# A change to a kernel

A Trainium2 kernel in Tile for eight cores. Each change is traced through the code before it is run; then its result is given, and at the end why.

## The inputs

From the reference program:

~~~python
D_MODEL = 2048
BATCH = 1
SEQ = 256
DEPTH = 1
CTX_LEN = 256
GRID_W = 64
Q_BLOCK = 128
ROPE_THETA = 10000.0
EPS = 1e-6
ADA_CHUNKS = 6
A_HEADS = 16
A_KV_HEADS = 4
A_HEAD_DIM = 128
B_HEADS = 8
B_HEAD_DIM = 64
B_V_DIM = 2 * B_HEAD_DIM
A_Q = A_HEADS * A_HEAD_DIM
A_KV = A_KV_HEADS * A_HEAD_DIM
B_QK = B_HEADS * 2 * B_HEAD_DIM
B_V = B_HEADS * B_V_DIM
KV_WIDTH = 2 * A_KV + B_QK + B_V
IN_WIDTH = KV_WIDTH + A_Q + B_QK + 2 * D_MODEL
D_FF = -(-8 * D_MODEL // (3 * 256)) * 256
kernel_name = "hybrid_gqa_diffattn_prefix_dit_block"
_drawn_inputs = setup_float32
def setup_float32(seed: int = 0) -> dict:
    key = jax.random.key(0)
    ks = jax.random.split(key, 24)
    f32 = jnp.float32
    L = DEPTH
    def w(k, shape, fan_in, s=1.0):
        return jax.random.normal(k, shape, f32) * (s * fan_in ** -0.5)
    def gain(k, shape):
        return 1.0 + 0.05 * jax.random.normal(k, shape, f32)
    return {
        'x': jax.random.normal(ks[0], (BATCH, SEQ, D_MODEL), f32),
        'c': jax.random.normal(ks[1], (BATCH, D_MODEL), f32),
        'ctx': jax.random.normal(ks[2], (BATCH, CTX_LEN, D_MODEL), f32),
        'c_ctx': jax.random.normal(ks[3], (D_MODEL,), f32),
        'w_ada': w(ks[4], (L, D_MODEL, ADA_CHUNKS * D_MODEL), D_MODEL, 0.5),
        'b_ada': 0.02 * jax.random.normal(ks[5], (L, ADA_CHUNKS * D_MODEL), f32),
        'norm1_g': gain(ks[6], (L, D_MODEL)),
        'w_in': w(ks[7], (L, D_MODEL, IN_WIDTH), D_MODEL),
        'q_norm_a': gain(ks[8], (L, A_HEAD_DIM)),
        'k_norm_a': gain(ks[9], (L, A_HEAD_DIM)),
        'q_norm_b': gain(ks[10], (L, B_HEAD_DIM)),
        'k_norm_b': gain(ks[11], (L, B_HEAD_DIM)),
        'lam_q1': 0.1 * jax.random.normal(ks[12], (L, B_HEAD_DIM), f32),
        'lam_k1': 0.1 * jax.random.normal(ks[13], (L, B_HEAD_DIM), f32),
        'lam_q2': 0.1 * jax.random.normal(ks[14], (L, B_HEAD_DIM), f32),
        'lam_k2': 0.1 * jax.random.normal(ks[15], (L, B_HEAD_DIM), f32),
        'subln_g': gain(ks[16], (L, B_V_DIM)),
        'w_br_a': w(ks[17], (L, A_Q, D_MODEL), A_Q),
        'w_br_b': w(ks[18], (L, B_V, D_MODEL), B_V),
        'w_out': w(ks[19], (L, D_MODEL, D_MODEL), D_MODEL),
        'norm2_g': gain(ks[20], (L, D_MODEL)),
        'w_ff_gate': w(ks[21], (L, D_MODEL, D_FF), D_MODEL),
        'w_ff_up': w(ks[22], (L, D_MODEL, D_FF), D_MODEL),
        'w_ff_down': w(ks[23], (L, D_FF, D_MODEL), D_FF),
    }
def setup_float32(seed=0):
    import zlib
    import numpy as np
    out = dict(_drawn_inputs(seed))
    spreads = {}
    factors = {'norm1_g': 8.0,
     'q_norm_a': 8.0,
     'k_norm_a': 8.0,
     'q_norm_b': 8.0,
     'k_norm_b': 8.0,
     'lam_q1': 8.0,
     'lam_k1': 4.166,
     'lam_q2': 64.0,
     'lam_k2': 8.0,
     'subln_g': 7.505,
     'norm2_g': 3.681}
    for name, (base, spread) in spreads.items():
        noise = np.random.default_rng([zlib.crc32(name.encode()), seed]).standard_normal(out[name].shape)
        drawn = base * np.exp(spread * noise) if base else spread * noise
        out[name] = __import__('jax').numpy.asarray(drawn.astype(out[name].dtype))
    for name, factor in factors.items():
        out[name] = (out[name] * factor).astype(out[name].dtype)
    return out
def setup_inputs():
    return {k: jnp.asarray(v).astype(jnp.bfloat16) for k, v in setup_float32(0).items()}
~~~

## The kernel

This version passes the check below. Parts that the changes do not touch are left out, as marked.

~~~python
import math
import numpy as np
import ml_dtypes
import concourse.bass as bass
from concourse import mybir
BF = mybir.dt.bfloat16
F32 = mybir.dt.float32
F16 = mybir.dt.float16
AF = mybir.ActivationFunctionType
ALU = mybir.AluOpType
AX = mybir.AxisListType
C8 = ("core_a", "core_b", "hbm")
EPS = 1e-6
GROUPS = [list(range(8))]
LIMIT = 4
def input_shard_spec():
    return {
# ... lines 18 to 23 left out
        "w_ff_down": (None, C8, None),
    }
def _rope_tables():
    def ang(hd):
        nf = hd // 4
        freqs = (10000.0 ** (-np.arange(nf, dtype=np.float32) / nf)).astype(np.float32)
        row = np.repeat(np.arange(4, dtype=np.float32), 64)
        col = np.tile(np.arange(64, dtype=np.float32), 4)
        return np.concatenate([row[:, None] * freqs, col[:, None] * freqs], axis=-1)
    a, b = ang(128), ang(64)
    t = np.concatenate([np.cos(a), np.sin(a), np.cos(b), np.sin(b)], axis=-1).astype(np.float32)
    return np.ascontiguousarray(t.reshape(2, 128, 192).transpose(1, 0, 2))
def kernel(tc, ins, outs):
    nc = tc.nc
    V, A, P, T, S = nc.vector, nc.scalar, nc.gpsimd, nc.tensor, nc.sync
    SYNC = mybir.DependencyInfo(mybir.DependencyClass.Sync, mybir.DependencyReason.DATA)
    NOSYNC = mybir.DependencyInfo(mybir.DependencyClass.NoSync, mybir.DependencyReason.DATA)
    hist = []
    def wd(dst, src):
        d = S.dma_start(out=dst, in_=src)
        if len(hist) >= 8:
            tc.add_manual_dep(d.ins, hist[-LIMIT].ins.name, SYNC, reason="bound the loads in flight")
        hist.append(d)
        return d
# ... lines 48 to 53 stand in the diff
         tc.sbuf_pool(name="tmp", bufs=2) as tmp, \
         tc.psum_pool(name="ps", bufs=4) as psp, \
         tc.psum_pool(name="pp", bufs=4) as ppp:
        def bank(name="pb"):
            return psp.tile([128, 512], F32, tag="b", name=name)
        def bankp(name="pp"):
            return ppp.tile([128, 512], F32, tag="p", name=name)
        def bankb(name="pbb"):
            return psp.tile([128, 1024], BF, tag="b", name=name)
        def bankbp(name="ppb"):
            return ppp.tile([128, 1024], BF, tag="p", name=name)
        def bankh(name="pbh"):
            return psp.tile([128, 1024], F16, tag="b", name=name)
# ... lines 67 to 74 stand in the diff
        hT = hbuf[:, 0:4096].bitcast(F16).rearrange("p (k n) -> p k n", k=16)
# ... lines 76 to 85 stand in the diff
                send(*a, **k)(block_collective=block)
            sv = cst.tile([128, 128], BF, name="sv")
            tgb = cst.tile([128, 1024], F32, name="tgb")
            xc = tgb[:, 0:512].bitcast(BF).rearrange("p (i d) -> p i d", i=2)
            xcn = tgb[:, 512:1024].bitcast(F16).rearrange("p (i d) -> p i d", i=2)
            tg = tgb[:].rearrange("p (a j n) -> p a j n", a=2, j=2)
            sq2 = cst.tile([128, 2, 256], F32, name="sq2")
            sqb = cst.tile([128, 2, 256], BF, name="sqb")
            onec = cst.tile([128, 1], BF, name="onec")
            xst = sq2[:].rearrange("p j n -> p (j n)").bitcast(F16).rearrange("p (i k n) -> p i k n", i=2, k=16)
            scr = cst.tile([128, 2, 384], F32, name="scr")
            act = scr[:].rearrange("p t n -> p (t n)").bitcast(BF).rearrange("p (k n) -> p k n", k=6)
            TA = cst.tile([128, 2, 2, 2, 128], F32, name="TA")
            wl = TA[:].rearrange("p a b c d -> p (a b c d)").bitcast(BF).rearrange("p (k g c) -> p k g c", k=16, g=2)
            ident = cst.tile([128, 128], BF, name="ident")
# ... lines 101 to 103 left out
            ones = cst.tile([128, 128], F32, name="ones")
            rope = scr[:].rearrange("p t n -> p (t n)")[:, 0:384].rearrange("p (t n) -> p t n", t=2)
            gv = cst.tile([1, 768], BF, name="gv")
            gq = cst.tile([128, 384], F32, name="gq")
            sg = cst.tile([128, 128], F32, name="sg")
            onesb = cst.tile([1, 128], BF, name="onesb")
# ... lines 110 to 114 left out
            m1 = cst.tile([128, 2, 2, 2], F32, name="m1")
            xo = cst.tile([128, 2, 256], BF, name="xo")
            def warm(n, bk=bankp):
                pw_ = bk("warm")
                for _ in range(n):
                    T.matmul(pw_[:], identh[:], xst[:].rearrange("p i k n -> p (i k n)")[:, 0:512], start=True, stop=True)
            pid = S.partition_id()
            S.dma_start(out=xc[:, 0, :], in_=ins["x"][0, bass.ds(pid * 32, 32), :].rearrange("n (q d) -> (n q) d", q=4))
            bav = ins["b_ada"][0].rearrange("(c r j q) -> c r j q", c=6, r=8, j=2)
            wada = ins["w_ada"][0].rearrange("(k p) c -> p k c", p=128)
            def load_ada(ch, step=4):
                w = slot()[:, 0:4096].rearrange("p (k c) -> p k c", k=16)
                for k in range(0, 16, step):
                    wd(w[:, k:k + step, :], wada[:, k:k + step, bass.ds(pid * 256 + 2048 * ch, 256)])
                return w
            wa = {0: load_ada(0)}
            for j in range(2):
                S.dma_start(out=sv[50 + 6 * j:56 + 6 * j, :], in_=bav[:, bass.ds(pid, 1), j, :].rearrange("c r q -> (c r) q"))
            S.dma_start(out=sv[48:50, :], in_=ins["norm2_g"][0].rearrange("(r j q) -> r j q", r=8, j=2)[bass.ds(pid, 1), :, :].rearrange("r j q -> (r j) q"))
            wa[1] = load_ada(1)
            m1_done = []
            def ada_mv(w, ch, out2):
                for j in range(2):
                    pm = bank("pm")
                    for k in range(16):
                        T.matmul(pm[:, 0:2], w[:, k, 128 * j:128 * j + 128], sc[:, k, :], start=(k == 0), stop=(k == 15))
                    e_ = V.tensor_scalar(out=out2[j], in0=pm[:, 0:2], scalar1=svT[:, 50 + 6 * j + ch:51 + 6 * j + ch], scalar2=None, op0=ALU.add)
                    m1_done.append(e_)
# ... lines 143 to 146 left out
            def coff(base, kind):
                if kind == "q":
                    return pid * 256 + base
                if kind == "h":
                    return (pid >> 1) * 128 + base
                return pid * 128 + base
            wB, wA = {}, {}
            def load_wi(segs, dst, width, parts, kk):
                ds = []
                for k0, n in parts:
                    w = slot()[:, 0:n * width].rearrange("p (k c) -> p k c", k=n)
                    for a in range(0, n, kk):
                        m = min(kk, n - a)
                        for o, w_, base, kind in segs:
                            ds.append(wd(w[:, a:a + m, o:o + w_], win[:, k0 + a:k0 + a + m, bass.ds(coff(base, kind), w_)]))
                    for k in range(n):
                        dst[k0 + k] = w[:, k, :]
                return ds
            EN = mybir.EngineType
            with tc.manual_schedule(engines={EN.PE, EN.DVE, EN.Activation, EN.Pool, EN.SP}):
                V.memset(mhalf[:], -0.5)
                V.memset(ones[:], 1.0)
                V.memset(onesb[:], 1.0)
                V.memset(onec[:], 1.0)
                A.dma_start(out=sv[0:16, :], in_=ins["c"][0].rearrange("(k p) -> k p", p=128))
                A.dma_start(out=sv[16:32, :], in_=ins["c_ctx"][:].rearrange("(k p) -> k p", p=128))
                A.dma_start(out=ident[:], in_=ident_d[:])
                A.dma_start(out=xc[:, 1, :], in_=ins["ctx"][0].rearrange("n (q d) -> (n q) d", q=4))
# ... lines 175 to 177 left out
                P.dma_start(out=sv[32:48, :], in_=ins["norm1_g"][0].rearrange("(k p) -> k p", p=128))
                for nm, o, w_ in (('q_norm_a', 0, 128), ('k_norm_a', 128, 128), ('q_norm_b', 256, 64), ('k_norm_b', 320, 64), ('subln_g', 384, 128), ('lam_q1', 512, 64), ('lam_k1', 576, 64)):
                    P.dma_start(out=gv[:, o:o + w_], in_=ins[nm][:, :])
                pv = bankb()
                T.transpose(pv[:, 0:32], sv[0:32, :], ident[0:32, 0:32])
                V.tensor_copy(svT[:, 0:32], pv[:, 0:32])
                A.activation(th[:], svT[:, 0:32], AF.Tanh, scale=0.5)
                ssq = cst.tile([128, 2], F32, name="ssq")
                jk = hbuf[:, 0:1024].bitcast(F32)
                jk2 = hbuf[:, 1024:2048].bitcast(F32)
                V.scalar_tensor_tensor(out=jk[:, 0:512], in0=xc[:, 0, :], scalar=1.0, in1=xc[:, 0, :], op0=ALU.mult, op1=ALU.mult, accum_out=ssq[:, 0:1])
                A.activation(jk2[:, 0:512], xc[:, 1, :], AF.Square, accum_out=ssq[:, 1:2])
                V.tensor_scalar(out=th[:], in0=th[:], scalar1=0.5, scalar2=0.5, op0=ALU.mult, op1=ALU.add)
                V.tensor_tensor(out=sc[:].rearrange("p k c -> p c k"), in0=th[:].rearrange("p (c k) -> p c k", c=2),
                                in1=svT[:, 0:32].rearrange("p (c k) -> p c k", c=2), op=ALU.mult)
                psq = bank("psq")
                T.matmul(psq[:, 0:2], grp[:], ssq[:], start=True, stop=True)
                rsx = cst.tile([128, 2], F32, name="rsx")
                V.tensor_scalar(out=rsx[:], in0=psq[:, 0:2], scalar1=1.0 / 2048, scalar2=EPS, op0=ALU.mult, op1=ALU.add)
                P.tensor_tensor(out=rsx[:], in0=rsx[:], in1=mhalf[:, 0:2], op=ALU.pow)
                V.tensor_scalar(out=xcn[:, 0, :], in0=xc[:, 0, :], scalar1=rsx[:, 0:1], scalar2=None, op0=ALU.mult)
                A.activation(xcn[:, 1, :], xc[:, 1, :], AF.Copy, scale=rsx[:, 1:2])
                for i in range(2):
                    pt = bankh()
                    for c in range(4):
# ... lines 203 to 209 stand in the diff
                        T.transpose(pv2[:, 0:62], sv[0:62, :], ident[0:62, 0:62])
# ... lines 211 to 217 stand in the diff
                S.dma_start(out=rope, in_=rope_d[:])
# ... lines 219 to 226 stand in the diff
                                       in1=n1g.rearrange("p (r j) -> p r j", r=8).unsqueeze(3).to_broadcast([128, 8, 2, 2]),
                                       op0=ALU.add, op1=ALU.mult)
                def modulate(hdst, src, cond):
                    for k in range(16):
                        r, j = k // 2, k % 2
                        sca, shi = A1[:, r, j, cond:cond + 1], g1[:, r, 0, j, cond:cond + 1]
                        dst, s_ = hdst[:, k, :].rearrange("p (r n) -> p r n", r=8), src[:, :, k, :]
                        if k % 3 != 2:
                            V.tensor_scalar(out=dst, in0=s_, scalar1=sca, scalar2=shi, op0=ALU.mult, op1=ALU.add)
                        else:
                            A.activation(dst, s_, AF.Identity, bias=shi, scale=sca)
                modulate(hT, xg, 0)
            load_wi(SEGA, wA, 512, ((0, 8), (8, 8)), 4)
            wgt = [slot()[:, 0:4096].rearrange("p (k c) -> p k c", k=16) for _ in range(2)]
# ... lines 241 to 246 stand in the diff
                for k in range(0, nk, step):
                    wd(w[:, k:k + step, :], src[0].rearrange("(k p) c -> p k c", p=128)[:, k:k + step, :])
                return w
            wbb = wload(ins["w_br_b"], 8, 4)
            wba = wload(ins["w_br_a"], 16, 4)
            for ch in (2, 3, 4):
                wa[ch] = load_ada(ch)
            wot = wload(ins["w_out"], 16, 4)
            qk = cst.tile([128, 2, 5, 128], F16, name="qk")
            kc = cst.tile([128, 2, 2, 128], F16, name="kc")
            vv = cst.tile([128, 4, 2, 128], BF, name="vv")
# ... lines 258 to 260 left out
            oT = cst.tile([128, 3, 256], BF, name="oT")
            def f_tile(n, name):
                return tmp.tile([128, 384], F32, tag="f", bufs=7, name=name)[:, 0:n]
            def sums(parts, n, width, mid=None):
                sj = tmp.tile([128, 384], F32, tag="sj", bufs=2, name="sj")[:, 0:n * width]
                A.activation(sj, parts, AF.Square, scale=width ** -0.5)
                ms = tmp.tile([128, 4], F32, tag="ms", bufs=4, name="ms")
                V.reduce_sum(ms[:, 0:n], sj.rearrange("p (n w) -> p n w", n=n), axis=AX.X)
                V.tensor_scalar(out=ms[:, 0:n], in0=ms[:, 0:n], scalar1=EPS, scalar2=None, op0=ALU.add)
                rr = tmp.tile([128, 4], F32, tag="rr", bufs=6, name="rr")
                if mid is not None:
                    mid()
                P.tensor_tensor(out=rr[:, 0:n], in0=ms[:, 0:n], in1=mhalf[:, 0:n], op=ALU.pow)
                return rr
# ... lines 275 to 281 stand in the diff
                for rt in range(2):
                    pA.append(bank("pa"))
                for rt, ks in ((0, range(0, 8)), (1, range(0, 8)), (0, range(8, 16)), (1, range(8, 16))):
                    for k in ks:
                        T.matmul(pA[rt][:], hT[:, k, 128 * rt:128 * rt + 128], wA[k][:, 0:512], start=(k == 0), stop=(k == 15))
                        yield 0.263
                for kv in range(2):
                    pb = bankp("pca")
                    pCA.append(pb)
                    for rt in range(2):
                        for k in range(16):
                            T.matmul(pb[:, 128 * rt:128 * rt + 128], hcT[:, k, 128 * rt:128 * rt + 128],
                                     wA[k][:, 256 + 128 * kv:384 + 128 * kv], start=(k == 0), stop=(k == 15))
                            yield 0.066
                def gate(ab, j, after=None):
                    pg = bankp("pg")
                    for k in range(16):
                        T.matmul(pg[:, 0:256], wgt[ab][:, k, 128 * j:128 * j + 128], hT[:, k, :], start=(k == 0), stop=(k == 15))
                        if k < 15:
                            yield 0.131
                    A.activation(tg[:, ab, j, :], pg[:, 0:256], AF.Tanh, scale=0.5)
# ... lines 303 to 307 left out
                def matvec(n):
                    for _ in range(n):
                        if not mvs:
                            return
                        ch, j, k = mvs.pop(0)
                        if not pm:
                            pm.append(bankp("pm"))
                        o = 4 * ch + 2 * j
                        T.matmul(pm[0][:, o:o + 2], wa[ch][:, k, 128 * j:128 * j + 128], sc[:, k, :], start=(k == 0), stop=(k == 15))
# ... lines 317 to 320 left out
                for ch in range(2, 5):
                    V.tensor_tensor(out=ad[:, ch - 2, :, :], in0=pm[0][:, 4 * ch:4 * ch + 4].rearrange("p (j c) -> p j c", j=2),
                                    in1=svT[:, 50 + ch:57 + ch:6].unsqueeze(2).to_broadcast([128, 2, 2]), op=ALU.add)
                V.tensor_scalar(out=gm[:], in0=ad[:, 0, :, 0], scalar1=0.5, scalar2=None, op0=ALU.mult)
                V.scalar_tensor_tensor(out=A2[:], in0=ad[:, 2, :, 0], scalar=1.0, in1=svT[:, 48:50], op0=ALU.add, op1=ALU.mult)
                V.tensor_copy(xso[1][:, :, 128], ad[:, 1, :, 0])
# ... lines 327 to 339 left out
            class Attn:
# ... lines 341 to 371 left out
                def copy(self, i, eng):
                    st = tmp.tile([128, 512], BF, tag="st", bufs=4, name="st")
                    (V.tensor_copy if eng is V else A.copy)(st[:], self.pt[i][:, 0:512])
                    self.st[i] = st
# ... lines 376 to 408 left out
            with tc.manual_schedule(engines={EN.PE, EN.DVE, EN.Activation, EN.Pool}):
# ... lines 410 to 543 left out
                def diff(g):
# ... lines 545 to 547 left out
                    o0 = tmp.tile([128, 128], F32, tag="o0", name="o0")
# ... lines 549 to 564 left out
                ds = []
# ... lines 566 to 602 left out
                wait_o = send(bufO[:], oT[:, 2, :])
# ... lines 604 to 613 left out
                A.copy(qT[:, 0:2, :].rearrange("p a b -> p (a b)"), pka[:, 512:1024])
                fill(0.9)
                for rt in range(2):
                    T.transpose(pka[:, rt * 128:rt * 128 + 128], kc[:, rt, 0, :], identh[:])
                V.tensor_copy(kT[:, 0, :], pka[:, 0:512])
                A.copy(vv[:, 0:2, 0, :], pCA[1][:, 0:256].rearrange("p (r d) -> p r d", r=2))
                fill(0.6)
                wait_o(block_collective=True)
                B = Attn([(qt, hd, None) for qt in range(2) for hd in range(2)], 0, bank, bankb)
                def heads(qt):
                    poa = bankb("poa")
                    oas = []
                    for hd in range(2):
                        oa = tmp.tile([128, 128], BF, tag="oa", bufs=4, name="oa")
                        if hd == 0:
                            V.tensor_scalar(out=oa[:], in0=B.po[2 * qt + hd][:, 0:128], scalar1=B.rc[2 * qt + hd][:], scalar2=None, op0=ALU.mult)
                        else:
                            A.activation(oa[:], B.po[2 * qt + hd][:, 0:128], AF.Copy, scale=B.rc[2 * qt + hd][:])
                        oas.append(oa)
                    fill(0.3)
                    for hd in range(2):
                        T.transpose(poa[:, 128 * hd:128 * hd + 128], oas[hd][:], ident[:])
                    V.tensor_copy(oT[:, qt, :], poa[:, 0:256])
                    bcast(bufA[:, 2048 * qt:2048 * qt + 2048].rearrange("p (r b) -> p r b", r=8), oT[:, qt, :])
# ... lines 638 to 642 left out
                B.copy(0, V)
                fill(0.4)
                B.trans(1)
                B.copy(1, V)
# ... lines 647 to 655 left out
                B.copy(2, V)
                fill(0.3)
                B.trans(3)
                B.copy(3, A)
                B.recip(2)
                B.recip(3)
                B.out(2)
                fill(0.5)
                B.out(3)
                heads(1)
                fill_to(10000)
                mg = cst.tile([128, 2, 2, 128], BF, name="mg")
# ... lines 668 to 674 stand in the diff
                    for j in range(2):
                        for r in range(8):
                            T.matmul(pbb[:, 128 * j:128 * j + 128], wbb[:, r, 128 * j:128 * j + 128], bufO[:, r, 128 * t:128 * t + 128], start=(r == 0), stop=(r == 7))
                    mb = f_tile(256, "mb")
                    V.scalar_tensor_tensor(out=mb.rearrange("p (j n) -> p j n", j=2), in0=tg[:, 1, :, 128 * t:128 * t + 128], scalar=1.0,
                                           in1=pbb[:, 0:256].rearrange("p (j n) -> p j n", j=2), op0=ALU.add, op1=ALU.mult)
                    pba = bank("pba")
                    for j in range(2):
                        for r in range(8):
                            for hd in range(2):
                                T.matmul(pba[:, 128 * j:128 * j + 128], wba[:, 2 * r + hd, 128 * j:128 * j + 128], bA[:, t, r, hd, :],
                                         start=(r == 0 and hd == 0), stop=(r == 7 and hd == 1))
                    ma = f_tile(256, "ma")
                    V.scalar_tensor_tensor(out=ma.rearrange("p (j n) -> p j n", j=2), in0=tg[:, 0, :, 128 * t:128 * t + 128], scalar=1.0,
                                           in1=pba[:, 0:256].rearrange("p (j n) -> p j n", j=2), op0=ALU.add, op1=ALU.mult)
                    V.tensor_tensor(out=mg[:, t, :, :].rearrange("p j n -> p (j n)"), in0=ma, in1=mb, op=ALU.add)
                    bcast(bufB[:, t, :, :], mg[:, t, :, :].rearrange("p j n -> p (j n)"))
                    sent4.append(cc.last_trigger)
                sent5 = []
                def out_proj(t):
                    pw = bankp("pw")
                    for j in range(2):
                        for jj in range(2):
                            for r in range(8):
                                T.matmul(pw[:, 128 * j:128 * j + 128], wot[:, 2 * r + jj, 128 * j:128 * j + 128], bB[:, t, r, jj, :],
                                         start=(jj == 0 and r == 0), stop=(jj == 1 and r == 7))
                    xs = xso[t]
                    for j in range(2):
# ... lines 703 to 710 stand in the diff
                pxo = bankb("pxo")
                for j in range(2):
                    for t in range(2):
                        T.transpose(pxo[:, 256 * j + 128 * t:256 * j + 128 * t + 128], xo[:, t, 128 * j:128 * j + 128], ident[:])
                V.tensor_copy(xoT[:].rearrange("p a b -> p (a b)"), pxo[:, 0:512])
                out_proj(0)
                out_proj(1)
            identf = cst.tile([128, 128], F32, name="identf")
            P.tensor_copy(identf[:], ident[:])
# ... lines 720 to 735 stand in the diff
                return rs2
            def make_rB(rs2):
                prs = bank("prs")
                for t in range(2):
                    V.tensor_scalar(out=drs[:, t, :], in0=identf[:], scalar1=rs2[:, t:t + 1], scalar2=None, op0=ALU.mult)
                    T.matmul(prs[:, 128 * t:128 * t + 128], ones[:], drs[:, t, :], start=True, stop=True)
                rBc.append(V.tensor_copy(rB[:], prs[:, 0:256]))
            fg = ins["w_ff_gate"][0].rearrange("(k p) c -> p k c", p=128)
            fu = ins["w_ff_up"][0].rearrange("(k p) c -> p k c", p=128)
            wg0, wg1 = {}, {}
            for k0 in range(0, 16, 4):
                w = slot()[:, 0:3072].rearrange("p (k g c) -> p k g c", k=4, g=2)
                for a in range(0, 4, 2):
                    for gu, f_ in enumerate((fg, fu)):
                        wd(w[:, a:a + 2, gu, :], f_[:, k0 + a:k0 + a + 2, 0:384])
                for k in range(4):
                    wg0[k0 + k] = w[:, k, :, :]
            for d in hist[-4:]:
                tc.add_manual_dep(d.ins, sent4[1].ins.name, SYNC, reason="the exchange of the merged rows goes ahead of the loads")
            n0 = len(hist)
            last_cols = []
            for k0 in range(0, 16, 6):
                n = min(6, 16 - k0)
                w = slot()[:, 0:640 * n].rearrange("p (k g c) -> p k g c", k=n, g=2)
                for a in range(0, n, 2):
                    for gu, f_ in enumerate((fg, fu)):
                        wd(w[:, a:a + 2, gu, :], f_[:, k0 + a:k0 + a + 2, 384:704])
                last_cols.append((k0, n, w))
                for k in range(n):
                    wg1[k0 + k] = w[:, k, :, :]
            for d in hist[n0:n0 + 4]:
                tc.add_manual_dep(d.ins, sent5[0].ins.name, SYNC, reason="the exchange of the rows goes ahead of the loads")
            V.memset(act[64:128, 5, :], 0.0)
            def ff_mm(fts, hooks={}):
                pg = {f: [(bank if f in (2, 5) else bankp)("pgu") for _ in range(2 if f < 5 else 1)] for f in fts}
                if len(fts) == 3:
                    for k in range(16):
                        for f in fts:
                            for gu, pb in enumerate(pg[f]):
                                T.matmul(pb[:, 0:128], wg0[k][:, gu, 128 * f:128 * f + 128], bx[0][:, k // 2, k % 2, :], start=(k == 0), stop=(k == 15))
                        if (0, k) in hooks:
                            hooks[0, k]()
                for t in range(len(fts) == 3, 2):
                    for f in fts:
                        for gu, pb in enumerate(pg[f]):
                            for k in range(16):
                                lh = wg0[k][:, gu, 128 * f:128 * f + 128] if f < 3 else wg1[k][:, gu, 128 * f - 384:128 * f - 256] if f < 5 else wl[:, k, :, :].rearrange("p a b -> p (a b)")
                                T.matmul(pb[:, 128 * t:256 + t - 128 * (1 - t)], lh, bx[t][:, k // 2, k % 2, :], start=(k == 0), stop=(k == 15))
                        if (t, f) in hooks:
                            hooks[t, f]()
                return pg
            def ff_ev(pg):
                for f, pb in pg.items():
                    n = 128 if f < 5 else 64
                    pgt = pb[0][0:n]
                    pup = pb[1] if f < 5 else pb[0][64:128]
                    rb = rB[:] if f < 5 else rB[64:128]
                    bs = tmp.tile([128, 2], F32, tag="bs", bufs=4, name="bs")
                    for i, b_ in enumerate((pgt, pup)):
                        c_ = V.tensor_copy(bs[0:n, i:i + 1], b_[:, 256:257])
                        tc.add_manual_dep(c_.ins, rBc[0].ins.name, NOSYNC, reason="the row scales come first")
                    bg, bu = bs[0:n, 0:1], bs[0:n, 1:2]
                    ta = f_tile(256, "ta")
                    tu = f_tile(256, "tu")
                    V.tensor_tensor(out=ta[0:n], in0=pgt[:, 0:256], in1=rB[0:n], op=ALU.mult)
                    V.tensor_tensor(out=tu[0:n], in0=pup[:, 0:256], in1=rb, op=ALU.mult)
                    sl = f_tile(256, "sl")
                    A.activation(sl[0:n], ta[0:n], AF.Silu, bias=bg)
                    ev = V.scalar_tensor_tensor(out=act[0:n, f, :], in0=tu[0:n], scalar=bu, in1=sl[0:n], op0=ALU.add, op1=ALU.mult)
                    evs.append(ev)
# ... lines 806 to 812 stand in the diff
                    c_ = V.tensor_copy(wl[:, k0:k0 + n, :, :], w[:, :, :, 256:320])
# ... lines 814 to 870 stand in the diff
~~~

## The check

Each version is built for the chip and then run in the instruction-level simulator with its race detector on. The run must end, and the outputs must be finite and agree with the reference within bounds. A version can fail by a data race, a semaphore race, a deadlock, NaN or inf, wrong values, a read of memory that it has not written, or a refusal by the build. The simulator fills memory that was never written with NaN and refuses most reads of bytes that still belong to an earlier tile. Tile gives a tile its slot at its first write; tiles of one tag take their slots in the order in which the code first writes them, while other ready work may be reordered; a deadlock over slots is found when the kernel is built.

## Change 1, to the kernel above

~~~diff
--- before.py
+++ after.py
@@ -48,6 +48,7 @@
     ident_d = nc.inline_tensor(np.eye(128, dtype=np.float32).astype(ml_dtypes.bfloat16), "ident_const")
     identh_d = nc.inline_tensor(np.eye(128, dtype=np.float16), "identh_const")
     grp_d = nc.inline_tensor(np.kron(np.eye(32, dtype=np.float32), np.ones((4, 4), dtype=np.float32)), "grp_const")
+    own_d = nc.inline_tensor(np.repeat(np.eye(8, dtype=np.float32)[:, None, :], 128, axis=1), "own_const")
     rope_d = nc.inline_tensor(_rope_tables(), "rope_const")
     with tc.sbuf_pool(name="cst", bufs=1) as cst, \
          tc.sbuf_pool(name="ring", bufs=12) as ring, \
@@ -67,8 +68,8 @@
         def slot():
             return ring.tile([128, 4224], BF, tag="w", name="w")
         g1 = cst.tile([128, 8, 2, 2, 2], F32, name="g1")
-        gss = cst.tile([128, 8, 2], F32, name="gss")
-        bufA = cst.tile([128, 4112], BF, name="bufA")
+        gg = cst.tile([128, 8, 2], F32, name="gg")
+        bufA = cst.tile([128, 4144], BF, name="bufA")
         bufO = cst.tile([128, 8, 256], BF, name="bufO")
         bufB = cst.tile([128, 2, 8, 256], BF, name="bufB")
         hbuf = cst.tile([128, 8192], BF, name="hbuf")
@@ -76,10 +77,10 @@
         hcT = hbuf[:, 4096:8192].bitcast(F16).rearrange("p (k n) -> p k n", k=16)
         cg = bufA[:, 0:4096].bitcast(F16).rearrange("p (r k n) -> p r k n", r=8, k=16)
         xg = bufB[:].rearrange("p j r n -> p (j r n)").bitcast(F16).rearrange("p (r k n) -> p r k n", r=8, k=16)
-        with tc.collective(replica_groups=GROUPS, shared_outs=[g1[:], gss[:], bufA[:], bufB[:], bufO[:]], sems=16) as cc:
+        with tc.collective(replica_groups=GROUPS, shared_outs=[g1[:], gg[:], bufA[:], bufB[:], bufO[:]], sems=16) as cc:
             sem = list(cc.sems)
-            def send(dst, src, pat="R p f -> S p R f", form="repeat"):
-                s = sem.pop(0)
+            def send(dst, src, pat="R p f -> S p R f", form="repeat", s=None):
+                s = sem.pop(0) if s is None else s
                 inc = cc.remote_dma_broadcast_einops(dst, src, remote_sem=s, **{form: pat})
                 return lambda **k: cc.wait_inc(s, inc, acquire=[dst], **k)
             def bcast(*a, block=False, **k):
@@ -203,7 +204,9 @@
                         T.transpose(pt[:, 128 * c:128 * c + 128], xcn[:, i, 128 * c:128 * c + 128], identh[:])
                     V.tensor_copy(xst[:, i, :, :].rearrange("p (q c) n -> p c n q", q=4), pt[:, 0:512].rearrange("p (c n q) -> p c n q", c=4, q=4))
                     if i == 0:
-                        wait_x = send(xg.rearrange("p r k n -> p r (k n)"), xst[:, 0, :, :].rearrange("p k n -> p (k n)"))
+                        s0 = sem.pop(0)
+                        inc0 = cc.remote_dma_broadcast_einops(xg.rearrange("p r k n -> p r (k n)"), xst[:, 0, :, :].rearrange("p k n -> p (k n)"),
+                                                              remote_sem=s0, repeat="R p f -> S p R f")
                         for nm, o, w_ in (('lam_q2', 640, 64), ('lam_k2', 704, 64)):
                             P.dma_start(out=gv[:, o:o + w_], in_=ins[nm][:, :])
                         pv2 = bankb()
@@ -211,7 +214,8 @@
                         V.tensor_copy(svT[:, 32:62], pv2[:, 32:62])
                 for ch in range(2):
                     ada_mv(wa[ch], ch, [m1[:, ch, j, :] for j in range(2)])
-                wait_1 = send(g1[:].rearrange("p r a b c -> p r (a b c)"), m1[:].rearrange("p a b c -> p (a b c)"))
+                inc0 += cc.remote_dma_broadcast_einops(g1[:].rearrange("p r a b c -> p r (a b c)"), m1[:].rearrange("p a b c -> p (a b c)"),
+                                                       remote_sem=s0, repeat="R p f -> S p R f")
                 warm(10)
                 dB = load_wi(SEGB, wB, 384, ((0, 8),), 4)
                 load_wi(SEGB, wB, 384, ((8, 4),), 4)
@@ -219,8 +223,7 @@
                 load_wi(SEGB, wB, 384, ((12, 4),), 4)
                 for d in dB[:4]:
                     tc.add_manual_dep(d.ins, m1_done[-1].ins.name, SYNC, reason="the first exchanges go ahead of the loads")
-                wait_x()
-                wait_1()
+                cc.wait_inc(s0, inc0, acquire=[g1[:], bufB[:]])
                 wait_c = send(cg.rearrange("p r k n -> p r (k n)"), xst[:, 1, :, :].rearrange("p k n -> p (k n)"))
                 tc.add_manual_dep(cc.last_trigger.ins, dB[3].ins.name, SYNC, reason="the first loads go ahead of the exchange of ctx")
                 V.scalar_tensor_tensor(out=A1[:], in0=g1[:, :, 1, :, :], scalar=1.0,
@@ -241,6 +244,8 @@
             for ab in (1, 0):
                 for k in range(0, 16, 4):
                     wd(wgt[ab][:, k:k + 4, :], win[:, k:k + 4, bass.ds(pid * 256 + GT[ab], 256)])
+            own = cst.tile([128, 8], F32, name="own")
+            S.dma_start(out=own[:], in_=own_d[:].rearrange("a p r -> p a r")[:, bass.ds(pid, 1), :].rearrange("p a r -> p (a r)"))
             wd(xo[:], ins["x"][0].rearrange("(t p) c -> p t c", p=128)[:, :, bass.ds(pid * 256, 256)])
             def wload(src, nk, step):
                 w = slot()[:, 0:256 * nk].rearrange("p (k c) -> p k c", k=nk)
@@ -275,7 +280,9 @@
             ad = cst.tile([128, 4, 2, 2], F32, name="ad")
             gm = cst.tile([128, 2], F32, name="gm")
             A2 = cst.tile([128, 2], F32, name="A2")
-            xso = [cst.tile([128, 2, 128 + t], BF, name=f"xso{t}") for t in range(2)]
+            xso0 = cst.tile([128, 256], BF, name="xso0")
+            xso1 = cst.tile([128, 262], BF, name="xso1")
+            xso = [xso0[:].rearrange("p (j c) -> p j c", j=2), xso1[:, 0:258].rearrange("p (j c) -> p j c", j=2)]
             xoT = cst.tile([128, 2, 256], BF, name="xoT")
             pA, pCA, pbb, mbs = [], [], [], []
             def steps():
@@ -668,7 +675,7 @@
                 xn_ = cst.tile([128, 2, 2, 128], BF, name="xnew")
                 bA = bufA[:, 0:4096].rearrange("p (t r h n) -> p t r h n", t=2, r=8, h=2)
                 bB = bufB[:].rearrange("p t r (j n) -> p t r j n", j=2)
-                bx = [bufA[:, 0:2048].rearrange("p (r j c) -> p r j c", r=8, j=2), bufA[:, 2048:4112].rearrange("p (r j c) -> p r j c", r=8, j=2)]
+                bx = [bufA[:, 0:2048].rearrange("p (r j c) -> p r j c", r=8, j=2), bufA[:, 2048:4144].rearrange("p (r c) -> p r c", r=8)[:, :, 0:258].rearrange("p r (j c) -> p r j c", j=2)]
                 sent4 = []
                 def merge(t):
                     pbb = bankp("pbb")
@@ -703,8 +710,9 @@
                         V.scalar_tensor_tensor(out=xn_[:, t, j, :], in0=pw[:, 128 * j:128 * j + 128], scalar=gm[:, j:j + 1], in1=xoT[:, j, 128 * t:128 * t + 128],
                                                op0=ALU.mult, op1=ALU.add)
                         A.activation(xs[:, j, 0:128], xn_[:, t, j, :], AF.Copy, scale=A2[:, j:j + 1])
-                    bcast(bx[t].rearrange("p r j c -> p r (j c)"), xs[:].rearrange("p j c -> p (j c)"))
-                    sent5.append(cc.last_trigger)
+                    if t == 0:
+                        bcast(bx[0].rearrange("p r j c -> p r (j c)"), xso0[:])
+                        sent5.append(cc.last_trigger)
                     A.activation(sqb[:, :, 128 * t:128 * t + 128], xn_[:, t, :, :], AF.Square, scale=2048 ** -0.5)
                 merge(0)
                 merge(1)
@@ -720,16 +728,16 @@
             drs = cst.tile([128, 2, 128], F32, name="drs")
             rB = cst.tile([128, 256], F32, name="rB")
             rBc = []
+            e5 = bufA[:, 2048:4144].rearrange("p (r c) -> p r c", r=8)
             def row_sums():
                 pss = bank("pss")
                 for t in range(2):
                     for j in range(2):
                         T.matmul(pss[:, t:t + 1], sqb[:, j, 128 * t:128 * t + 128], onec[:], start=(j == 0), stop=(j == 1))
-                ssl = cst.tile([128, 2], F32, name="ssl")
-                V.tensor_copy(ssl[:], pss[:, 0:2])
-                bcast(gss[:], ssl[:])
+                V.tensor_copy(xso1[:, 258:262].bitcast(F32), pss[:, 0:2])
+                bcast(bufA[:, 2048:4144].bitcast(F32).rearrange("p (r c) -> p r c", r=8), xso1[:].bitcast(F32))
                 ss2 = cst.tile([128, 2], F32, name="ss2")
-                V.reduce_sum(ss2[:], gss[:].rearrange("p r t -> p t r"), axis=AX.X)
+                V.reduce_sum(ss2[:], e5[:, :, 258:262].bitcast(F32).rearrange("p r t -> p t r"), axis=AX.X)
                 V.tensor_scalar(out=ss2[:], in0=ss2[:], scalar1=EPS, scalar2=None, op0=ALU.add)
                 rs2 = cst.tile([128, 2], F32, name="rs2")
                 P.tensor_tensor(out=rs2[:], in0=ss2[:], in1=mhalf[:, 0:2], op=ALU.pow)
@@ -806,7 +814,7 @@
             evs = []
             rs2 = []
             with tc.manual_schedule(engines={EN.PE}):
-                pg = ff_mm((0, 1, 2), hooks={(0, 9): lambda: rs2.append(row_sums()), (1, 0): lambda: make_rB(rs2[0])})
+                pg = ff_mm((0, 1, 2), hooks={(0, 2): lambda: rs2.append(row_sums()), (1, 0): lambda: make_rB(rs2[0])})
             ff_ev(pg)
             for i, (k0, n, w) in enumerate(last_cols):
                 if i % 2:
@@ -814,57 +822,77 @@
                 else:
                     c_ = A.copy(wl[:, k0:k0 + n, :, :], w[:, :, :, 256:320])
                 tc.add_manual_dep(c_.ins, evs[-1].ins.name, NOSYNC, reason="the earlier columns come first")
-            for f in (3, 4, 5):
-                ff_ev(ff_mm((f,)))
             wa[5] = load_ada(5)
-            ada_mv(wa[5], 5, [ad[:, 3, j, :] for j in range(2)])
-            gB = cst.tile([128, 256], F32, name="gB")
-            xnat = cst.tile([128, 2, 256], BF, name="xnat")
-            pgB = bank("pgB")
-            for j in range(2):
-                dgt = tmp.tile([128, 128], F32, tag="o0", name="dgt")
-                V.tensor_scalar(out=dgt[:], in0=identf[:], scalar1=ad[:, 3, j, 0:1], scalar2=None, op0=ALU.mult)
-                T.matmul(pgB[:, 128 * j:128 * j + 128], ones[:], dgt[:], start=True, stop=True)
-            V.tensor_copy(gB[:], pgB[:, 0:256])
-            pxn = bankb("pxn")
-            for t in range(2):
-                for j in range(2):
-                    T.transpose(pxn[:, 256 * t + 128 * j:256 * t + 128 * j + 128], xn_[:, t, j, :], ident[:])
-            V.tensor_copy(xnat[:].rearrange("p a b -> p (a b)"), pxn[:, 0:512])
+            xm = slot()[:, 0:4096].rearrange("p (t r j n) -> p t r j n", t=2, r=8, j=2)
+            with tc.manual_schedule(engines={EN.PE}):
+                for f in (3, 4, 5):
+                    ff_ev(ff_mm((f,)))
+                    if f == 3:
+                        ada_mv(wa[5], 5, [ad[:, 3, j, :] for j in range(2)])
+                        gl = cst.tile([128, 2], F32, name="gl")
+                        V.tensor_copy(gl[:], ad[:, 3, :, 0])
+                        bcast(gg[:], gl[:])
+                        for t in range(2):
+                            for r in range(8):
+                                A.activation(xm[:, t, r, :, :], xn_[:, t, :, :], AF.Copy, scale=own[:, r:r + 1])
             wdn = []
             for g in range(3):
-                w = slot()[:, 0:4096].rearrange("p (k c) -> p k c", k=2)
-                for kk in range(2):
-                    k = 2 * g + kk
-                    for h in range(2):
-                        cs_ = slice(1024 * h, 1024 * h + 1024)
-                        if k < 5:
-                            wd(w[:, kk, cs_], ins["w_ff_down"][0, 128 * k:128 * k + 128, cs_])
-                        else:
-                            wd(w[0:64, kk, cs_], ins["w_ff_down"][0, 640:704, cs_])
-                            wd(w[64:128, kk, cs_], ins["w_ff_down"][0, 576:640, cs_])
-                wdn.append(w)
-            pT = hbuf[:, 4096:8192].rearrange("p (t s n) -> p t s n", t=2, s=8)
-            fin = cst.tile([128, 2, 256], BF, name="fin")
-            bo = bufA[:, 0:4096].rearrange("p (t r b) -> p t r b", t=2, r=8)
-            for t in range(2):
-                for c in range(4):
-                    pd = (bank if c % 2 else bankp)("pd")
-                    for k in range(6):
-                        T.matmul(pd[:], act[:, k, 128 * t:128 * t + 128], wdn[k // 2][:, k % 2, 512 * c:512 * c + 512], start=(k == 0), stop=(k == 5))
-                    o = pT[:, t, 2 * c:2 * c + 2, :].rearrange("p s n -> p (s n)")
-                    V.tensor_copy(o[:, 0:256], pd[:, 0:256])
-                    A.copy(o[:, 256:512], pd[:, 256:512])
-                bcast(bufB[:, t, :, :], pT[:, t, :, :], pat="R p S f -> S p R f", form="rearrange")
-            for t in range(2):
-                pf = bank("pf")
-                for r in range(8):
-                    T.matmul(pf[:, 0:256], ident[:], bufB[:, t, r, :], start=(r == 0), stop=(r == 7))
-                fs = f_tile(256, "fs")
-                V.tensor_tensor(out=fs[:], in0=pf[:, 0:256], in1=gB[:], op=ALU.mult)
-                fin_op = V.tensor_tensor(out=fin[:, t, :], in0=fs[:], in1=xnat[:, t, :], op=ALU.add)
-                bcast(bo[:, t, :, :], fin[:, t, :])
-            for t in range(2):
-                d = S.dma_start(out=outs[0][0, 128 * t:128 * t + 128, :].rearrange("p (r b) -> p r b", r=8), in_=bo[:, t, :, :])
-                if t == 0:
-                    tc.add_manual_dep(d.ins, fin_op.ins.name, SYNC, reason="the last exchange goes first")
+                wdn.append(slot()[:, 0:4096].rearrange("p (k c) -> p k c", k=2))
+            for h in range(2):
+                cs_ = slice(1024 * h, 1024 * h + 1024)
+                for k in range(6):
+                    w = wdn[k // 2][:, k % 2, cs_]
+                    if k < 5:
+                        wd(w, ins["w_ff_down"][0, 128 * k:128 * k + 128, cs_])
+                    else:
+                        wd(w[0:64], ins["w_ff_down"][0, 640:704, cs_])
+                        wd(w[64:128], ins["w_ff_down"][0, 576:640, cs_])
+            pT = hbuf[:, 4096:8192].rearrange("p (t h s n) -> p t h s n", t=2, h=2, s=8)
+            bi = bufB[:].rearrange("p t r n -> p (t r n)").rearrange("p (t h r n) -> p t h r n", t=2, h=2, r=8)
+            bo = bufA[:, 0:4096].rearrange("p (t h r n) -> p t h r n", t=2, h=2, r=8)
+            fin = cst.tile([128, 2, 2, 128], BF, name="fin")
+            fin_op = []
+            xmc = xm.rearrange("p t r j n -> p t (r j) n")
+            ggc = gg[:].rearrange("p r j -> p (r j)")
+            def down(t, h, groups):
+                s0 = 0
+                for i, n in enumerate(groups):
+                    pd = (bank if i % 2 else bankp)("pd")
+                    for c in range(s0, s0 + n):
+                        for k in range(6):
+                            T.matmul(pd[:, 128 * (c - s0):128 * (c - s0) + 128], wdn[k // 2][:, k % 2, 1024 * h + 128 * c:1024 * h + 128 * c + 128],
+                                     act[:, k, 128 * t:128 * t + 128], start=(k == 0), stop=(k == 5))
+                    for c in range(s0, s0 + n):
+                        V.scalar_tensor_tensor(out=pT[:, t, h, c, :], in0=pd[:, 128 * (c - s0):128 * (c - s0) + 128], scalar=ggc[:, 8 * h + c:8 * h + c + 1],
+                                               in1=xmc[:, t, 8 * h + c, :], op0=ALU.mult, op1=ALU.add)
+                    s0 += n
+            def scatter(t, hs):
+                s_, inc = sem.pop(0), 0
+                for h in hs:
+                    inc += cc.remote_dma_broadcast_einops(bi[:, t, h, :, :], pT[:, t, h, :, :], remote_sem=s_, rearrange="R p S f -> S p R f")
+                return lambda: cc.wait_inc(s_, inc, acquire=[bufB[:]], block_collective=False)
+            def gather(t, hs, wait):
+                wait()
+                s_, inc = sem.pop(0), 0
+                for h in hs:
+                    pf = bank("pf")
+                    for r in range(8):
+                        T.matmul(pf[:, 0:128], bi[:, t, h, r, :], ident[:], start=(r == 0), stop=(r == 7))
+                    fin_op.append(V.tensor_copy(fin[:, t, h, :], pf[:, 0:128]))
+                    inc += cc.remote_dma_broadcast_einops(bo[:, t, h, :, :], fin[:, t, h, :], remote_sem=s_, repeat="R p f -> S p R f")
+                cc.wait_inc(s_, inc, acquire=[bufA[:]], block_collective=False)
+            with tc.manual_schedule(engines={EN.PE}):
+                for h in range(2):
+                    down(0, h, (4, 4))
+                w0 = scatter(0, (0, 1))
+                down(1, 0, (4, 4))
+                w1 = scatter(1, (0,))
+                down(1, 1, (2, 2, 2, 1, 1))
+                w2 = scatter(1, (1,))
+                gather(0, (0, 1), w0)
+                gather(1, (0,), w1)
+                gather(1, (1,), w2)
+            d0 = S.dma_start(out=outs[0][0, 0:128, :], in_=bo[:, 0, :, :, :].rearrange("p h r n -> p (h r n)"))
+            tc.add_manual_dep(d0.ins, fin_op[-1].ins.name, SYNC, reason="the last exchange goes first")
+            for h in range(2):
+                S.dma_start(out=outs[0][0, 128:256, 1024 * h:1024 * h + 1024], in_=bo[:, 1, h, :, :].rearrange("p r n -> p (r n)"))
~~~

### Trace

1. Hunks in order.
 - `own_d`: a new [8,128,8] f32 constant.
 - `gss` becomes `gg` [128,8,2]; `bufA` grows from 4112 to 4144 columns; `shared_outs` follows; `send` takes `s`.
 - The x and `g1` exchanges share semaphore `s0`, with one wait.
 - `own` is loaded into SBUF.
 - `xso` becomes views of `xso0` (256) and `xso1` (262). `bx[1]` gets a row pitch of 262.
 - `out_proj(1)` no longer sends; `row_sums` sends rows and sums together. Its hook moves from (0,9) to (0,2).
 - The tail is rewritten: `xm` in a ring slot, the gate exchanged through `gg`, `down` with transposed output, `scatter`, `gather`, output DMAs.

2. Shared `s0`. Two broadcasts increment it, and the only wait is `cc.wait_inc(s0, inc0, acquire=[g1[:], bufB[:]])` with `inc0` the sum of both. Can a fast core's increments satisfy it early? The sum is reached only when every increment of both exchanges has arrived, and no intermediate value is waited for. The acquire list covers both destinations, and `A1` and `modulate` are traced after it. Closed.

3. Semaphore count, `sems=16`. Pops in printed code: `s0` 1, `wait_c` 2, `wait_o` 3, `heads` 4 and 5, `merge` 6 and 7, `out_proj(0)` 8, `row_sums` 9, `gg` 10, three scatters 13, three gathers 16. The list empties exactly. The earlier version's printed pops come to 15, so one omitted pop would have fitted there and would overrun here. The printed code around `heads` and the merge calls shows no sign of a further exchange, but the left-out lines cannot be read.

4. `xso1` layout. `xso1[:, 0:258]` splits as j=2, c=129, so `xso[1][:, :, 128]` writes columns 128 and 257, and the activations write 0:128 and 129:257. The sums go to 258:262 as two f32 at byte 516, a multiple of 4. All 262 columns are written before `bcast(..., xso1[:].bitcast(F32))`, which moves 131 words. The destination 2048:4144 is 2096 bf16, or 1048 f32, or 8 × 131. `e5[:, r, 258:262]` begins at byte 4096+524r+516; for r=0, 3 and 7 these are 4612, 6184 and 8280, all multiples of 4. `bx[1]` takes the first 258 columns of each row, giving 129-column operands. Pairs read as f32 take their exponent from finite bf16 values. Closed.

5. Is `bx[1]` read before its exchange? The hook (0,2) runs inside the t=0 loop, which touches only `bx[0]`. The t=1 loop is traced after `row_sums`, whose `bcast` acquires 2048:4144. On PE the `pss` matmuls wait for `sqb` of t=1, produced by Activation from `xn_`; that needs `out_proj(1)`, already issued on PE. No cycle.

6. Does the late send overwrite `bA[:, 1]` on a slower core? The payload depends on `pw` for t=1, which reads `bB[:, 1]` received from all cores; each of those sent it after its own `merge(1)` matmuls had read `bA[:, 1]`. Ordered by data.

7. Ring of 12. First writes: wa0, wa1, B 3–5, A 6–7, gates 8–9, wbb 10, wba 11, wa2–4 12–14, wot 15, wg0 16–19, wg1 20–22, wa5 23, `xm` 24, wdn 25–27. With wot released, live tiles are 4+3+1+1+3=12. Can `xm` block the wdn loads for ever? Its writer needs only `xn_`, `own` and the slot left by wba or an earlier one, none of which depends on wdn. The `hist[-LIMIT]` links point only backwards. No deadlock.

8. `own`. `own_d` viewed as p,a,r and sliced at `pid` gives row `pid` of the identity on each partition. `xm[:, t, r]` is therefore `xn_` for r=pid and 0 elsewhere, and summing over eight cores adds the residual once. The DMA precedes the reads in the code and writes all 8 columns.

9. Gate. `ada_mv` writes `ad[:, 3, j, :]`; `gl` takes condition 0; `gg` index 2r+j is chunk r,j of 128 channels. `ggc[:, 8*h + c]` is channel chunk 1024h+128c, matching the weight slice in `down`. `gg` has no earlier printed user, so an early remote write meets no reader.

10. `down`. lhsT is [ff, 128 channels], rhs `act[:, k, tokens]`, so the output is [channels, tokens]. Groups are (4,4) or (2,2,2,1,1), each summing to 8; the largest fills one 512-column bank. Does a later `start` harm an earlier chunk in the bank? The Trainium skill's PSUM page says it clears bits but not data, and the earlier chunk has already finished k=5, so nothing more accumulates there. VectorE reads follow all of that bank's matmuls in the code; Tile serializes pairs of engines on a bank. One PSUM input and one SBUF tensor input are legal. `act[64:128, 5]` is zero and its weight rows are loaded from finite data.

11. PSUM slots. During `ff_mm((0,1,2))`, tag p holds 4, and tag b holds 2 plus `pss` and `prs`. Later, f=3 and f=4 take two p each, two `pm` and f=5 take b, then `pd` alternates. Each is released by a VectorE or ScalarE reader that does not need the following PE work.

12. `scatter`: S indexes c, so core c receives chunk 8h+c in `bi[:, t, h, R, :]`. Overwriting `bB`: each sender's `pT` depends on `act`, hence on `rB`, hence on the row exchange from all cores, each of which sent after its `out_proj` reads. The old `hcT` bytes under `pT` are long consumed; Tile tracks that locally.

13. `gather`: `bi.T @ ident` summed over r gives [tokens, channels], copied to `fin[:, t, h]` and sent to `bo[:, t, h, r, n]`, channel 1024h+128r+n, as the output DMAs assume. Could it overwrite `bx` or `e5` on a slow core? `wait()` for t=0 needs every core's first scatter, which needs every core's complete `act`, after all `bx` reads and the sums. The t=1 gathers follow their own waits likewise. Two sends on one semaphore wait for their sum. The output DMAs follow the last acquire of `bufA`.

14. Cross-core waiting: all three scatters are traced before the first gather wait, so no core needs another's gather to send its scatters. Removed waits: x and `g1` (merged), `bx[1]` (merged into row sums), `gss`; each reader keeps one. Space falls: `gB` and `xnat` (2 KiB) go, against about 150 new bytes.

15. Rounding: residual plus partial is rounded to bf16 once on the owning core and the sum runs in f32 PSUM, comparable to the former bf16 partials.

16. Weighing: no fault was found. The riskiest access is the remote write of `bo` into `bufA` over `bx`, closed by `wait()` before the sends in `gather`. The remaining doubt is the exactly exhausted semaphore list. The forecast is a pass.

Verdict before the run: it passes the check (chance of passing: 80 in 100).

### Result

The version passed the check.

## Why change 1 passed

A near version produced NaN or inf:

~~~text
concourse.bass_interp.WorkerFailure: Worker process crashed during simulation: 3 (exit code 1), 5 (exit code 1), 6 (exit code 1)
Worker 3 raised bass_rust.NonfiniteError: xso1_397 has 1 nan elements, 0.0029818702290076333%
(The other workers' errors are in this exception's `raised`, and on stderr.)
~~~

From that version to this one:

~~~diff
--- before.py
+++ after.py
@@ -736,5 +736,5 @@
                         T.matmul(pss[:, t:t + 1], sqb[:, j, 128 * t:128 * t + 128], onec[:], start=(j == 0), stop=(j == 1))
                 V.tensor_copy(xso1[:, 258:262].bitcast(F32), pss[:, 0:2])
-                bcast(e5, xso1[:])
+                bcast(bufA[:, 2048:4144].bitcast(F32).rearrange("p (r c) -> p r c", r=8), xso1[:].bitcast(F32))
                 ss2 = cst.tile([128, 2], F32, name="ss2")
                 V.reduce_sum(ss2[:], e5[:, :, 258:262].bitcast(F32).rearrange("p r t -> p t r"), axis=AX.X)
~~~

The riskiest place is the payload that carries bf16 rows and f32 sums in one tensor. `V.tensor_copy(xso1[:, 258:262].bitcast(F32), pss[:, 0:2])` puts two f32 words into four bf16 columns, so a bf16 reader sees each word as two unrelated 16-bit halves. A low half is mantissa bits and can spell a bf16 NaN although the sum is finite.

The near version sent `bcast(e5, xso1[:])`, a bf16 access. The message reports 1 NaN in `xso1_397`: 0.0029818702290076333% is 1 of 33536, which is 128 × 262, the whole tile counted as bf16. The element is not named. The passing version holds the same bytes and its outputs are finite, so no row value was NaN; the upper half of a finite sum is a finite bf16 value too. That leaves the low half of a sum in columns 258 to 261. Every one of those columns had been written, so unwritten memory is not the explanation.

The passing line sends `xso1[:].bitcast(F32)`, 131 words a partition. Each of the first 129 words takes sign and exponent from a finite bf16 value in its upper half, and the last two are the sums themselves. The bytes and destination are unchanged.

The deciding rule follows from the message and the two runs: the simulator tests an operand for finiteness in the dtype of the access. A chip run of either version: not run.

The trace in hindsight. The forecast was right. Step 4 decided it: "Pairs read as f32 take their exponent from finite bf16 values" is what the near version's one-line difference confirms, though the step did not say that a bf16 send would fail.

Step 7 is too narrow in "the slot left by wba or an earlier one": by its own list `xm` is the 24th ring tile and `wba` the 11th, so with 12 slots twelve earlier tiles must have been released, and `wba` with those before it are only eleven. No deadlock results either way.

Step 14's "about 150 new bytes" recounts to 112 before padding: `own` 32, `gl` 8, `bufA` 64, `xso1` 8.

Step 16 is loose in "closed by `wait()` before the sends": that call holds no engine and no send; it makes this core's later accesses of `bufB` wait. The order holds all the same, because each send carries `fin`, which comes from matmuls that read `bi`.

Step 3 rested partly on left-out lines; the pass settles that 16 semaphores suffice.

To carry over. When a change packs f32 values into a bf16 buffer to send both at once, check the dtype in which the transfer reads the packed bytes: f32 words seen as bf16 halves can trip the simulator's finiteness test, while finite bf16 pairs seen as f32 stay finite.
